# A change to a kernel

A Trainium2 kernel in raw Bass. Each change is traced through the code before it is run; then its result is given, and at the end why.

## The inputs

From the reference program:

~~~python
D_MODEL = 1024
BATCH = 1
SEQ = 512
DEPTH = 2
DEC_BATCH = 8
DEC_SEQ = 1
PAST_LEN = 512
PAGE_SIZE = 128
N_SB_LAYERS = (DEPTH + 1) // 2
N_RET_LAYERS = DEPTH // 2
SB_HEADS = 8
SB_HEAD_DIM = 64
SB_WIDTH = SB_HEADS * SB_HEAD_DIM
QBLOCK = 128
SB_BIAS_INIT = -6.0
POOL_WINDOWS = (2, 4, 8, 16)
POOL_GROUP = 128
POOL_WIDTH = len(POOL_WINDOWS) * POOL_GROUP
POOL_BUF = max(POOL_WINDOWS) - 1
EVEN_IN = 3 * SB_WIDTH + POOL_WIDTH
EVEN_MIX = SB_WIDTH + POOL_WIDTH
RET_HEADS = 4
RET_QK_DIM = 256
RET_V_DIM = 512
RET_QK_WIDTH = RET_HEADS * RET_QK_DIM
RET_V_WIDTH = RET_HEADS * RET_V_DIM
ODD_IN = 2 * RET_QK_WIDTH + 2 * RET_V_WIDTH
RET_CHUNK = 128
ROPE_BASE = 10000.0
D_FF = 2816
N_SUB = 3
NORM_EPS = 1e-6
kernel_name = 'hybrid_stickbreak_pool_retention_step'
_drawn_inputs = setup_inputs
def setup_inputs(seed: int = 0) -> dict:
    key = jax.random.key(seed)
    ks = jax.random.split(key, 22)
    f32 = jnp.float32
    n_pages = PAST_LEN // PAGE_SIZE
    n_used = DEC_BATCH * n_pages
    n_phys = n_used + max(1, n_used // 4)
    nrm = lambda k, shape, s: jax.random.normal(k, shape, f32) * s
    page_table = jax.random.permutation(ks[8], n_phys)[:n_used].reshape(DEC_BATCH, n_pages).astype(jnp.int32)
    return {
        'x_prompt': nrm(ks[0], (BATCH, SEQ, D_MODEL), 1.0),
        'x_sample': nrm(ks[1], (DEC_BATCH, DEC_SEQ, D_MODEL), 1.0),
        'c_prompt': nrm(ks[2], (BATCH, D_MODEL), 1.0),
        'c_sample': nrm(ks[3], (DEC_BATCH, D_MODEL), 1.0),
        'cache_k': nrm(ks[4], (N_SB_LAYERS, n_phys, PAGE_SIZE, SB_HEADS, SB_HEAD_DIM), 1.0),
        'cache_v': nrm(ks[5], (N_SB_LAYERS, n_phys, PAGE_SIZE, SB_HEADS, SB_HEAD_DIM), 1.0),
        'state_pool': nrm(ks[6], (N_SB_LAYERS, DEC_BATCH, POOL_BUF, POOL_WIDTH), 1.0),
        'state_ret': nrm(ks[7], (N_RET_LAYERS, DEC_BATCH, RET_HEADS, RET_QK_DIM, RET_V_DIM), 0.5),
        'page_table': page_table,
        'w_ada': nrm(ks[9], (DEPTH, D_MODEL, N_SUB * 3 * D_MODEL), 0.5 * D_MODEL ** -0.5),
        'b_ada': nrm(ks[10], (DEPTH, N_SUB * 3 * D_MODEL), 0.01),
        'norm_pre': 1.0 + nrm(ks[11], (DEPTH, N_SUB, D_MODEL), 0.05),
        'norm_post': 1.0 + nrm(ks[12], (DEPTH, N_SUB, D_MODEL), 0.05),
        'ffn_w_in': nrm(ks[13], (DEPTH, 2, D_MODEL, 2 * D_FF), D_MODEL ** -0.5),
        'ffn_w_out': nrm(ks[14], (DEPTH, 2, D_FF, D_MODEL), D_FF ** -0.5),
        'w_in_even': nrm(ks[15], (N_SB_LAYERS, D_MODEL, EVEN_IN), D_MODEL ** -0.5),
        'sb_bias': SB_BIAS_INIT + nrm(ks[21], (N_SB_LAYERS, SB_HEADS), 0.1),
        'pool_w': nrm(ks[16], (N_SB_LAYERS, len(POOL_WINDOWS), POOL_GROUP, POOL_GROUP), POOL_GROUP ** -0.5),
        'pool_scale': 1.0 + nrm(ks[17], (N_SB_LAYERS, POOL_WIDTH), 0.1),
        'w_out_even': nrm(ks[18], (N_SB_LAYERS, EVEN_MIX, D_MODEL), EVEN_MIX ** -0.5),
        'w_in_odd': nrm(ks[19], (N_RET_LAYERS, D_MODEL, ODD_IN), D_MODEL ** -0.5),
        'w_out_odd': nrm(ks[20], (N_RET_LAYERS, RET_V_WIDTH, D_MODEL), RET_V_WIDTH ** -0.5),
    }
def setup_inputs(seed=0):
    import zlib
    import numpy as np
    out = dict(_drawn_inputs(seed))
    spreads = {}
    factors = {'sb_bias': 8.0}
    for name, (base, spread) in spreads.items():
        noise = np.random.default_rng([zlib.crc32(name.encode()), seed]).standard_normal(out[name].shape)
        drawn = base * np.exp(spread * noise) if base else spread * noise
        out[name] = __import__('jax').numpy.asarray(drawn.astype(out[name].dtype))
    for name, factor in factors.items():
        out[name] = (out[name] * factor).astype(out[name].dtype)
    return out
~~~

## The kernel

This version passes the check below. Parts that the changes do not touch are left out, as marked.

~~~python
# ... lines 1 to 3 stand in the diff
F32 = mybir.dt.float32
F32R = mybir.dt.float32r
I32 = mybir.dt.int32
ACT = mybir.ActivationFunctionType
ALU = mybir.AluOpType
AX = mybir.AxisListType
P = 128
DM = 1024
SEQ = 512
NS = 8
KC = DM // P
HP = SEQ // 2
HS = NS // 2
HT = HP + HS
# ... lines 18 to 23 left out
PAGES = PAST // P
# ... lines 25 to 42 left out
WIDTH = {name: w for name, _, w in PLAN}
CHUNKS = 2 * 9 * KC
CGS = 32
# ... lines 46 to 49 left out
FIRST, SECOND, BOTH = slice(0, 1), slice(1, 2), slice(0, 2)
# ... lines 51 to 61 left out
POS, _p = {}, 0
for _name in ROWS:
    POS[_name] = _p
    _p += len(STEPS[_name])
TOTAL = _p
STAGE_OF = [name for name in ROWS for _ in STEPS[name]]
# ... lines 68 to 73 left out
    return sum(not kept(q) for q in range(p + 1))
# ... lines 75 to 115 left out
RAW_COUNT = [16 * sum(raw_slot(q) == raw_slot(p) for q in range(p + 1)) for p in range(TOTAL)]
def pairs_before(f):
    return sum(len(STEPS[f"in{g}"]) // 2 for g in range(f))
def outputs_in(b):
    return len(STEPS[OUTPUTS[b]]) // PARTS[OUTPUTS[b]]
def outputs_before(b):
    return sum(outputs_in(c) for c in range(b))
def acc_before(b):
    return sum(1 + outputs_in(c) for c in range(b))
def tail(name):
    return sum(hs == SECOND for _, hs in STEPS[name])
# ... lines 127 to 149 stand in the diff
ON_SCALAR[4, 1] = {"square0": 2.5, "square1": 3.5, "close": 5.5, "shift0": 7.5, "shift1": 8.5, "shift2": 8.5,
# ... lines 151 to 156 stand in the diff
    if b == 6:
        return 26 + x
    return 2 + 4 * (b - 1) + 2 * x + pre + (RH if b > 4 else 0)
FIRST_CUT = (0, 6, 12, 15, 16)
CG = 32
GROUPS = CHUNKS // KC
def ada_plan():
# ... lines 164 to 179 left out
    for b, name in enumerate(INPUTS):
# ... lines 181 to 188 left out
    last = CHUNKS - KC
# ... lines 190 to 238 left out
def decoder_step(nc, x_t, c_t, k_pages, v_pages, pool_past, ret_past, table, w_ada, b_ada, g_pre, g_post,
                 w_in, w_out, w_even, w_evout, w_odd, w_odout, bias_b, pool_w, pool_s, rope_c, rope_s, decay,
                 gammas, pool_r, rows, y_t, k_t, v_t, v_s, pool_p, pool_n, ret_p, ret_n):
    with ExitStack() as ctx:
# ... lines 243 to 256 left out
        X = sb("X", [KC, 2, HT])
        HH = sb("HH", [KC, 2, HT], F32R)
        low_at = top[0]
        HL = sb("HL", [KC, 2, HT], F32R)
        Y = at("Y", [KC, 2, HT], low_at)
# ... lines 262 to 279 left out
        ONES = sb("ONES", [P])
# ... lines 281 to 285 left out
        SQ = sb("SQ", [2, 2, HT])
        sg_at = top[0]
        SG = sb("SG", [2, 2, HT])
# ... lines 289 to 292 left out
        NT = sb("NT", [2, HT])
# ... lines 294 to 386 left out
        HHC, HLC = [HH[:, k] for k in range(KC)], [HL[:, k] for k in range(KC)]
# ... lines 388 to 396 left out
        PS = [ctx.enter_context(nc.psum_tensor(f"PS{i}", [P, 2, 512], F32)) for i in range(4)]
        ST = PS[2]
# ... lines 399 to 412 left out
        part_ok = [sem("part_ok_a"), sem("part_ok_b")]; folded = [sem("folded_a"), sem("folded_b")]
        var_ok = sem("var_ok"); ln_ok = sem("ln_ok"); exp_ok = sem("exp_ok"); newton = sem("newton")
        sum_done = [sem("sum_done_a"), sem("sum_done_b")]
        y_scaled = [sem("y_scaled_a"), sem("y_scaled_b")]; x_upd = [sem("x_upd_a"), sem("x_upd_b")]
        sq_ready = [sem("sq_ready_a"), sem("sq_ready_b")]; sq_used = [sem("sq_used_a"), sem("sq_used_b")]
# ... lines 418 to 436 left out
        def after(eng, s, n):
            if n > 0:
                eng.wait_ge(s, n)
        def even_sp(sp, load):
            for i in range(len(EV)):
                load("evin", i)
                if i == 3:
                    sp.wait_ge(unit_done, POS["evin"])
# ... lines 445 to 459 left out
        def even_pe(pe, products, ada_step, stats):
# ... lines 461 to 473 left out
            def values_past(q):
# ... lines 475 to 478 left out
                for p in range(PAGES):
                    for n in range(2):
                        b = 2 * q + n
                        c = p * P + 32 * (b % 4) + 8 * (b // 4)
                        last = nc.tensor.matmul(PS[3][32 * (b % 4):32 * (b % 4) + 8, 1, :], ZW[:, c:c + 8],
                                                PAGE[n][:, p, :], start=(p == 0), stop=(p == PAGES - 1),
                                                tile_position=(0, 32 * (b % 4)))
# ... lines 486 to 540 left out
            def values_unit(i, j):
                p = POS["evin"] + i
                at_ = weight_at(p)
# ... lines 544 to 658 left out
        def parts(p):
            if home_of(p) is not None:
                return HOME[home_of(p)][:, 0, :], HOME[home_of(p)][:, 1, :]
            at_, w = weight_at(p), WIDTH[STAGE_OF[p]]
# ... lines 663 to 665 left out
        def even_act(act, split_hi, evac_y, load_blocks, table, boundary):
# ... lines 667 to 687 left out
            def log(h):
                act.wait_ge(e_done, h + 1)
                nc.scalar.activation(SP[h % 4], SP[h % 4], ACT.Ln, bias=ONES[:, 0:1]).then_inc(l_done, 1)
# ... lines 691 to 693 left out
            for i, (r, hs) in enumerate(EV):
# ... lines 695 to 699 left out
                if r < 12:
                    act.wait_ge(unit_done, p + 1)
                    dst = UP[:, r, 16:16 + SEQ] if r < 4 else (QP, KP)[r // 4 - 1][:, r % 4, :]
                    nc.scalar.activation(halves(dst)[:, hs, :], PS[r % 2][:, hs, 0:HP], ACT.Copy).then_inc(ev_act, 1)
# ... lines 704 to 720 left out
            nc.scalar.activation(ZN[:, 1, :], ZN[:, 1, :], ACT.Ln, bias=ONES[:, 0:1]).then_inc(zn_act, 1)
            log(0)
            for tt in range(4):
                act.wait_ge(vt_done, tt + 1) if tt < 3 else act.wait_ge(unit_done, POS["evin"] + len(EV))
                nc.scalar.activation(VP[:, tt, :], PS[tt // 2][:, tt % 2, :], ACT.Copy).then_inc(vp_evac, 1)
# ... lines 726 to 732 left out
            def outputs(t):
                act.wait_ge(o_done, t + 1)
                nc.scalar.activation(OHC[t][:, :, 0:HP], halves(PS[2][:, t % 2, :]), ACT.Copy).then_inc(oh_ready, 1)
# ... lines 736 to 751 left out
            nc.scalar.activation(OHA[:, :, :, HP:HT], OS[:].rearrange("p t (a b) -> p t a b", a=2),
                                 ACT.Copy).then_inc(os_high, 1)
# ... lines 754 to 762 left out
        def even_dve(dve, split_lo, ada_evac, clear_acc, add_y, boundary):
            TREE = ((UP, UA), (UA, UB), (UB, UA), (UA, UB))
            def tree(g):
# ... lines 766 to 772 left out
                nc.vector.tensor_tensor(dst[:, g:4, lo:528], src[:, g:4, lo:528], src[:, g:4, lo - d:528 - d],
                                        ALU.add).then_inc(pool_step, 1)
# ... lines 775 to 822 left out
            def biased(h, j, src):
                nc.vector.tensor_scalar(ZS[h % 4][:, OFF[j]:OFF[j] + LEN[j]], src, HD ** -0.5, BIAS[:, h:h + 1],
                                        ALU.mult, ALU.add).then_inc(z_dve, 1)
            def softplus(h):
                dve.wait_ge(l_done, h + 1)
                dve.wait_ge(z_dve, 4 * h + 4 if h < 2 else sized_to(h // 2, h % 2))
                nc.vector.scalar_tensor_tensor(SP[h % 4], ZS[h % 4], 0.0, SP[h % 4], ALU.max,
                                               ALU.add).then_inc(sp_done, 1)
# ... lines 831 to 867 left out
            for i, (r, hs) in enumerate(EV):
# ... lines 869 to 901 left out
                if i == 26:
                    dve.wait_ge(kv_used, 4)
                    nc.vector.tensor_scalar(ZR[:], PS[2][:, 0, :], HD ** -0.5, BIAS[:, NS:NS + 1], ALU.mult,
                                            ALU.add).then_inc(zn_dve, 1)
# ... lines 906 to 909 left out
                if i == 27:
# ... lines 911 to 919 left out
                    nc.vector.scalar_tensor_tensor(ZN[:, 1, :], ZN[:, 0, :], 0.0, ZN[:, 1, :], ALU.max,
                                                   ALU.add).then_inc(zn_dve, 1)
                    softplus(0)
            dve.wait_ge(zn_pe, 2)
            dve.wait_ge(unit_done, POS["evin"] + len(EV))
# ... lines 925 to 972 left out
        def even_pool(pool):
# ... lines 974 to 978 left out
            def pages(src, b, n):
                for p in range(PAGES):
                    at_ = b * PAGES + p
# ... lines 982 to 984 left out
            pool.wait_ge(unit_done, POS["evin"])
# ... lines 986 to 1025 left out
        def odd_sp(sp, load):
            for i in range(len(OD)):
                load("odin", i)
                if i == 3:
                    sp.wait_ge(unit_done, POS["odin"])
# ... lines 1031 to 1044 left out
        def odd_pe(pe, products, ada_step, stats):
# ... lines 1046 to 1054 left out
            def cross(q):
                for n in range(4 * q, 4 * q + 4):
# ... lines 1057 to 1063 left out
                    nc.tensor.matmul(PS[3][CGS * j:CGS * j + CGS, 1, :], QM[:, d, CGS * b:CGS * b + CGS],
                                     STATE[n % NBUF], start=(b < 4 and d == 0), stop=(b >= 4 and d == 1),
                                     tile_position=(0, CGS * j)).then_inc(cross_done, 1)
# ... lines 1067 to 1129 left out
            def values(i, h, j, hs):
                p = POS["odin"] + i
                at_ = weight_at(p)
# ... lines 1133 to 1169 left out
            for i, (r, hs) in enumerate(OD):
# ... lines 1171 to 1176 left out
                else:
# ... lines 1178 to 1181 left out
                    elif what == "q" and hs == FIRST and j == 0:
                        pe.wait_ge(v_evac, 1)
                    elif what == "k":
                        pe.wait_ge(turn_half, 2 * m + 1) if j == 0 else pe.wait_ge(rot, 2 * m + 1)
                    elif what == "g" and hs == FIRST:
                        if j == 0:
                            pe.wait_ge(turn_half, 2)
                        elif j == 1:
# ... lines 1190 to 1192 left out
                    elif what == "g" and not full:
                        if j == 0:
                            pe.wait_ge(rot, 2 * m + 2)
                        elif j == 1:
# ... lines 1197 to 1199 left out
                    elif what == "g":
                        if h == 1 and j < 2:
                            pe.wait_ge(v_evac, 14 + 2 * j)
                        else:
                            pe.wait_ge(g_evac, 8 + 4 * (h - 1) + j - 1)
                    p = POS["odin"] + i
                    if full:
# ... lines 1207 to 1213 stand in the diff
                    else:
                        products(p, ps, HHC, HLC, 0, KC, hs, True, True, 4 if r == 0 and hs == SECOND else None)
                if hs == FIRST:
                    stats(4, 1, i)
                else:
                    side(place(i, 1))
            for i, (r, hs) in enumerate(STEPS["odout"]):
                q, n, part = i // 2, r // 2, r % 2
                if part == 0 and q >= 2:
# ... lines 1223 to 1226 left out
                if part == 0 and q == 1:
                    pe.wait_ge(g_evac, 20)
                products(POS["odout"] + i, PS[n % 2], OGHC, OGLC, 8 * part, 8, hs, part == 0, part == 1,
                         chunk_ok=ogl_ready if i < 2 else None)
                ada_step("odout", i)
                if hs == SECOND:
                    stats(5, 0, i - 16)
        def odd_act(act, split_hi, evac_y, rsqrt, load_blocks, table, boundary):
            def key_rows(h, b):
                act.wait_ge(kx_ready, h + 1)
                after(act, outer_done, PHASE * h + 8 * (b // 4 - 1) + 5 + b % 4)
                nc.scalar.activation(KMB[0:2 * CGS, b % 4, :], KX[0:2 * CGS, :].bitcast(F32), ACT.Copy,
                                     scale=ROWT[0:2 * CGS, 4 + b:5 + b]).then_inc(kmb_ready, 1)
            def bank(u):
# ... lines 1241 to 1250 left out
                elif what == "state":
                    after(act, rp_out, 32 * h)
                    act.wait_ge(bank_done, last_of(what, h, n))
                    nc.scalar.activation(RP[:, n, :], PS[2][:, 0, :], ACT.Copy).then_inc(bank_free, 1)
# ... lines 1255 to 1290 left out
            def high_out(c):
# ... lines 1292 to 1294 left out
                if c == 12:
                    act.wait_ge(unit_done, POS["odout"])
                nc.scalar.activation(OGHC[c], O32[:, c], ACT.Copy).then_inc(ogh_ready, 1)
# ... lines 1298 to 1306 left out
            for i, (r, hs) in enumerate(OD):
# ... lines 1308 to 1318 left out
                if what == "v" and j == 3:
                    tiles = range(2 * hs.start, 2 * hs.stop)
                    for tt in tiles:
                        if i == 3 and tt == 1:
                            boundary(4, 1, i - 0.5)
                        if tt + 1 < tiles.stop:
                            act.wait_ge(v_done, 1 if hs == FIRST else 2 if hs == SECOND else 3 * h + tt)
# ... lines 1326 to 1360 left out
        def odd_dve(dve, split_lo, ada_evac, clear_acc, add_y, refine, boundary):
# ... lines 1362 to 1405 left out
            def value_rows(h):
                dve.wait_ge(od_in, 64)
                dve.wait_ge(unit_done, POS["odin"] + (20 if h == 0 else OD_FULL + 8 * h))
# ... lines 1409 to 1418 left out
            def update(n):
# ... lines 1420 to 1422 left out
                nc.vector.scalar_tensor_tensor(STATE[n % NBUF], STATE[n % NBUF], GAMMA[h], PS[2][:, 1, :],
                                               ALU.mult, ALU.add).then_inc(st_new, 1)
            def center(h):
# ... lines 1426 to 1429 left out
                for t in range(4):
                    nc.vector.tensor_scalar(VR[:, t, :], VR[:, t, :], VM[:, 1, t:t + 1], None,
                                            ALU.add).then_inc(v_cent, 1)
            def add_square(h, e):
                dve.wait_ge(bank_free, last_of("mix", h, e))
                after(dve, sq_sum, 3 * h + e - 1)
                nc.vector.tensor_tensor(ACC[:, :, 0:HP], ACC[:, :, 0:HP], SQ[:, e % 2, :, 0:HP],
                                        ALU.add).then_inc(sq_sum, 1)
# ... lines 1438 to 1440 left out
            def rows_out(h):
# ... lines 1442 to 1448 left out
                nc.vector.tensor_scalar(XS[:, 8:9], XS[:, 7:8], 1.0, 1e-5, ALU.mult, ALU.add).then_inc(xv_ready, 1)
            def rows_norm(h):
# ... lines 1451 to 1456 left out
                nc.vector.scalar_tensor_tensor(f, t, 1.5, r, ALU.add, ALU.mult).then_inc(x_step, 1)
                dve.wait_ge(x_step, 5 * h + 5)
                nc.vector.tensor_scalar(XO[:], XO[:], XS[:, 6:7], f, ALU.subtract, ALU.mult).then_inc(xo_ready, 1)
            def bank(u):
# ... lines 1461 to 1479 left out
                elif what == "norm":
                    dve.wait_ge(bank_done, last_of(what, h, n))
                    nc.vector.tensor_scalar(VAR[:, :, 0:HP], halves(PS[2][:, 0, :]), 1.0 / RV, 1e-5, ALU.mult,
                                            ALU.add).then_inc(var_ok, 1)
# ... lines 1484 to 1570 left out
        def odd_pool(pool):
# ... lines 1572 to 1576 left out
            pool.wait_ge(lo_done, splits(POS["odin"] + AHEAD["odin"] - 1))
# ... lines 1578 to 1599 left out
        def _(sp):
# ... lines 1601 to 1634 left out
            for x, i, g, n in [(0, 0, 0, 4), (0, 1, 4, 4)] + [(1, i, g, n) for i, (g, n) in enumerate(LAST_PIECES)]:
                sp.wait_ge(x_upd[x], 10 + i + 1)
# ... lines 1637 to 1643 left out
        def _(pe):
            def ada_block(c, w):
# ... lines 1646 to 1648 left out
                for j in range(4):
                    last = nc.tensor.matmul(ADAP[CG * j:CG * j + CG, int(g == 1), 0:2 * P], CSP[:, k, :],
                                            w[:, 2 * P * j:2 * P * j + 2 * P], start=(k == 0), stop=(k == KC - 1),
                                            tile_position=(0, CG * j))
# ... lines 1653 to 1669 left out
            def fresh_products(p, ps, xh, xl, x, b, middle):
                high, low = parts(p)
                def part(w, src, g, start=False, stop=False):
# ... lines 1673 to 1689 left out
            def products(p, ps, xh, xl, k0, n, hs, first, last_k, b=None, chunk_ok=None, span=None, order=None,
                         ready=None, middle=None):
                high, low = parts(p)
                if b is not None:
                    fresh_products(p, ps, xh, xl, hs.start, b, middle)
                    return
                ks = order or range(*(span or (0, n)))
                pe.wait_ge(lo_done, splits(p))
                for i, k in enumerate(ks):
                    if chunk_ok is not None:
                        pe.wait_ge(chunk_ok, k0 + k + 1)
                    if ready is not None:
                        ready(k)
                    begin = first and i == 0 and (span is None or span[0] == 0)
                    end = last_k and i == len(ks) - 1 and (span is None or span[1] == n)
                    for t, (w, src) in enumerate(((high, xh), (high, xl), (low, xh))):
                        for x in range(hs.start, hs.stop):
                            last = nc.tensor.matmul(
                                ps[:, x, 0:HT], w[:, k * P:(k + 1) * P], src[k0 + k][:, x, :],
                                start=(begin and t == 0), stop=(end and t == 2))
                if span is None or span[1] == n:
                    last.then_inc(unit_done, 1)
            def stats(b, x, k):
                if b and k == tensor_slot(b, x, "sum"):
# ... lines 1714 to 1729 stand in the diff
            def ffn(f):
                b = SUB[f"out{f}"]
                name = f"in{f}"
                for i, (r, hs) in enumerate(STEPS[name]):
                    q = pairs_before(f) + i // 2
                    if r % 2 == 0:
                        after(pe, gate_evac, q)
                    else:
                        after(pe, up_evac, q)
# ... lines 1739 to 1748 stand in the diff
                    if hs == FIRST:
                        stats(b, 1, i)
                name = f"out{f}"
                pairs = [r // 2 for r, hs in STEPS[f"in{f}"][::2]]
                for i, (r, hs) in enumerate(STEPS[name]):
                    q, n, part = i // 2, r // 2, r % 2
                    if part == 0 and q == 0:
                        pe.wait_ge(gate_evac, pairs_before(f + 1))
                    if part == 0 and q == 1:
                        pe.wait_ge(up_evac, pairs_before(f + 1))
                    if part == 0 and q >= 2:
                        pe.wait_ge(y_act, outputs_before(b) + q - 1)
                        pe.wait_ge(y_dve, outputs_before(b) + q - 1)
                    if q == 0:
                        pe.wait_ge(gl_done, pairs_before(f) + pairs.index(10) + 1 if part == 0 else pairs_before(f + 1))
                    products(POS[name] + i, PS[n % 2], GHC, GLC, 11 * part, 11, hs, part == 0, part == 1)
                    ada_step(name, i)
                    if hs == SECOND:
                        stats(b + 1, 0, i - len(STEPS[name]) + tail(name))
            pe.wait_ge(silu_c, 1)
            pe.wait_ge(const_ok, 1)
            def first_blocks(q):
# ... lines 1771 to 1778 stand in the diff
            first_blocks(2)
            first_blocks(3)
            ada_turn(1)
            ffn(0)
            even_pe(pe, products, ada_step, stats)
            ffn(1)
            ffn(2)
            odd_pe(pe, products, ada_step, stats)
            ffn(3)
            pe.wait_ge(acc_step, acc_before(5) + outputs_in(5))
            nc.tensor.matmul(ST[:, 1, 0:HT], ONES[:], ACC[:, 1, :], start=True, stop=False)
            pe.wait_ge(sq_ready[1], 25)
            nc.tensor.matmul(ST[:, 1, 0:HT], ONES[:], SQ[:, (KC - 1) % 2, 1, :], start=False,
                             stop=True).then_inc(sum_done[1], 1)
        @block.scalar
        def _(act):
            def split_hi(p):
                if p < TOTAL and not kept(p):
                    w, from_ = WIDTH[STAGE_OF[p]], raw_at(p)
                    after(act, unit_done, WEIGHT_FREE[p])
                    act.wait_ge(raw_in[raw_slot(p)], RAW_COUNT[p])
                    nc.scalar.activation(parts(p)[0], RAW[:, from_:from_ + w], ACT.Copy).then_inc(hi_done, 1)
            def evac_y(name, i, q, n, hs):
# ... lines 1802 to 1804 left out
                act.wait_ge(unit_done, POS[name] + i + 1)
                squared = nc.scalar.activation(SQ[:, n % 2, hs], PS[n % 2][:, hs, 0:HT], ACT.Square)
                if q == outputs_in(5) - 1 and b == 5:
                    squared.then_inc(sq_ready[1], 1)
                nc.scalar.activation(Y[:, n, hs, 0:HP], PS[n % 2][:, hs, 0:HP], ACT.Copy,
# ... lines 1810 to 1814 left out
            def table(name):
                nc.scalar.preload_act_table_set(name)
            def rsqrt(r, xs, n=HT):
                act.wait_ge(var_ok, r + 1)
                nc.scalar.activation(RS[:, xs, 0:n], VAR[:, xs, 0:n], ACT.Ln).then_inc(ln_ok, 1)
                act.wait_ge(ln_ok, r + 1)
                nc.scalar.activation(RS[:, xs, 0:n], RS[:, xs, 0:n], ACT.Exp, scale=-0.5).then_inc(exp_ok, 1)
            def squares(b, x, n0):
                for n in range(n0, n0 + 2):
                    if b == 0:
# ... lines 1825 to 1831 stand in the diff
            def shift(b, x, chunks):
                act.wait_ge(mod_ready, 3 * b + 2)
                act.wait_ge(t_ready[x], 2 * b + chunks[0] // 4 + 1)
                for c in chunks:
                    nc.scalar.activation(Y[:, c, x, 0:HP], Y[:, c, x, 0:HP], ACT.Identity,
                                         bias=MOD[:, 24 * b + c, 0:1],
                                         scale=MOD[:, 24 * b + 8 + c, 0:1]).then_inc(h32_ready[x], 1)
            def high(b, x, g):
                act.wait_ge(samp[x], 2 * b + 2)
# ... lines 1841 to 1849 stand in the diff
                    rsqrt(root_index(b, x, 0), slice(x, x + 1))
                    if x and b in (2, 3, 5):
                        table(SILU_SET)
                if b == 6:
                    return
# ... lines 1855 to 1862 stand in the diff
                    rsqrt(root_index(b, x, 1), slice(x, x + 1))
                if k == at_.get("close"):
                    table(SILU_SET)
                if k == at_["shift0"]:
                    shift(b, x, range(0, 4))
                if k == at_["split0"]:
                    high(b, x, 0)
                if k == at_["shift1"] and (b, x) == (2, 0):
                    act.wait_ge(shifted, 8)
                    act.sem_inc(h32_ready[x], 4)
                elif k == at_["shift1"]:
                    shift(b, x, range(4, 6))
                if k == at_["shift2"] and (b, x) != (2, 0):
                    shift(b, x, range(6, 8))
                if k == at_["split1"]:
                    high(b, x, 1)
            def ffn(f):
                b = SUB[f"out{f}"]
                name = f"in{f}"
                for i, (r, hs) in enumerate(STEPS[name]):
                    p = POS[name] + i
# ... lines 1884 to 1887 left out
                    if hs == FIRST and i:
                        boundary(b, 1, i - 0.5)
                    if b and i == 0:
                        boundary(b, 1, 0)
                    if r % 2 == 0:
                        after(act, up_evac, q - 1)
                        act.wait_ge(unit_done, p + 1)
                        nc.scalar.activation(SG[:, s, hs], PS[0][:, hs, 0:HT], ACT.Silu).then_inc(gate_evac, 1)
                    else:
                        act.wait_ge(up_evac, q + 1)
                        nc.scalar.activation(GH[:, r // 2, hs], G32[:, s, hs], ACT.Copy).then_inc(gh_done, 1)
                    if hs == FIRST and (i or b == 0):
                        boundary(b, 1, i)
                table(ROOT_SET)
                name = f"out{f}"
                for i, (r, hs) in enumerate(STEPS[name]):
                    load_blocks(name, i)
                    split_hi(POS[name] + i + 2)
                    if hs == SECOND:
                        boundary(b + 1, 0, i - len(STEPS[name]) + tail(name) - 0.5)
                    if r % 2:
                        evac_y(name, i, i // 2, r // 2, hs)
                    if hs == SECOND:
                        boundary(b + 1, 0, i - len(STEPS[name]) + tail(name))
            act.wait_ge(c_in, 16)
            act.wait_ge(const_ok, 1)
            nc.scalar.activation(CSP[:, :, 0:NB], CS[:], ACT.Silu).then_inc(silu_c, 1)
            table(ROOT_SET)
            act.wait_ge(x_in, 16)
# ... lines 1917 to 1923 stand in the diff
            act.wait_ge(mod_ready, 2)
            for g in range(2):
                for c in (4 * g, 4 * g + 1):
                    nc.scalar.activation(Y[:, c, 0, 0:HP], Y[:, c, 0, 0:HP], ACT.Identity, bias=MOD[:, c, 0:1],
# ... lines 1928 to 1933 left out
            even_act(act, split_hi, evac_y, load_blocks, table, boundary)
            ffn(1)
            ffn(2)
            odd_act(act, split_hi, evac_y, rsqrt, load_blocks, table, boundary)
            ffn(3)
            boundary(6, 1, 0)
        @block.vector
        def _(dve):
# ... lines 1942 to 1948 left out
            def fill_mod(g):
# ... lines 1950 to 1954 left out
                nc.vector.tensor_tensor(dst, src, bias.to_broadcast([P, 4, 2, NB]), ALU.add).then_inc(mod_part, 1)
# ... lines 1956 to 1970 left out
            def add_y(name, i, q, n, hs):
# ... lines 1972 to 1978 left out
                if q < outputs_in(5) - 1 or b < 5:
                    dve.wait_ge(acc_step, acc_before(b) + 1 + q)
                    nc.vector.tensor_tensor(ACC[:, hs], ACC[:, hs], SQ[:, n % 2, hs], ALU.add).then_inc(acc_step, 1)
            def variance(x, n):
                nc.vector.tensor_scalar(VAR[:, x], ST[:, x, 0:HT], 1.0 / n, EPS, ALU.mult, ALU.add).then_inc(var_ok, 1)
            def refine(r, xs, n=HT):
# ... lines 1985 to 1990 left out
                nc.vector.scalar_tensor_tensor(rs, nt, 1.5, rs, ALU.add, ALU.mult).then_inc(newton, 1)
                dve.wait_ge(newton, 3 * r + 3)
            def scale_y(b, x, g):
                part = Y[:, 4 * g:4 * g + 4, x, :]
                nc.vector.tensor_tensor(part, part, RS[:, x:x + 1, :].to_broadcast([P, 4, HT]),
                                        ALU.mult).then_inc(y_scaled[x], 1)
            def add_x(b, x, g):
                dve.wait_ge(y_scaled[x], 2 * (b - 1) + g + 1)
                part = X[:, 4 * g:4 * g + 4, x, :]
                nc.vector.tensor_tensor(part, part, Y[:, 4 * g:4 * g + 4, x, :], ALU.add).then_inc(x_upd[x], 1)
# ... lines 2001 to 2003 left out
            def samples(b, x):
# ... lines 2005 to 2010 left out
                nc.vector.tensor_tensor(ys, ys, MOD[:, 24 * b:24 * b + 8, cols], ALU.add).then_inc(samp[x], 1)
            def shift(b, x, chunks):
                for c in chunks:
                    nc.vector.tensor_scalar(Y[:, c, x, 0:HP], Y[:, c, x, 0:HP], MOD[:, 24 * b + 8 + c, 0:1],
                                            MOD[:, 24 * b + c, 0:1], ALU.mult, ALU.add).then_inc(shifted, 1)
            def low(b, x, g):
                dve.wait_ge(hh_ready[x], 2 * b + g + 1)
# ... lines 2018 to 2023 stand in the diff
                    dve.wait_ge(sum_done[x], b)
                    variance(x, DM)
                if b and k == at_["refine_y"]:
                    refine(root_index(b, x, 0), slice(x, x + 1))
                for g in range(2):
                    if b and k == at_[f"scale{g}"]:
                        scale_y(b, x, g)
                    if b and k == at_[f"add{g}"]:
# ... lines 2032 to 2040 stand in the diff
                    if k == at_[f"norm{g}"]:
                        norm_x(b, x, g)
                if k == at_["norm1"]:
                    samples(b, x)
                if k == at_["shift1"] and (b, x) == (2, 0):
                    dve.wait_ge(t_ready[x], 2 * b + 2)
                    shift(b, x, range(4, 8))
                for g in range(2):
                    if k == at_[f"split{g}"]:
                        low(b, x, g)
            def ffn(f):
# ... lines 2052 to 2058 left out
                for i, (r, hs) in enumerate(STEPS[name]):
                    p = POS[name] + i
# ... lines 2061 to 2069 left out
                    if hs == FIRST:
                        boundary(b, 1, i)
# ... lines 2072 to 2075 left out
                for i, (r, hs) in enumerate(STEPS[name_out]):
                    split_lo(POS[name_out] + i + 2)
# ... lines 2078 to 2080 left out
                    if hs == SECOND:
                        boundary(b + 1, 0, i - len(STEPS[name_out]) + tail(name_out))
            nc.vector.memset(CSP[:], 0.0)
            nc.vector.memset(ONES[:], 1.0).then_inc(const_ok, 1)
# ... lines 2085 to 2090 left out
            nc.vector.tensor_scalar(sa1[:, :, 1, :], sa1[:, :, 1, :], 1.0, None, ALU.add)
            nc.vector.memset(sa2[:, :, 0, :], 1.0)
            nc.vector.tensor_copy(sa2[:, :, 1, :], gp)
            for s in range(6):
                last = nc.vector.tensor_scalar(sa2[:, s, 2, :], gq[:, s, :], 1.0 if s % 3 == 1 else 0.5, None,
# ... lines 2096 to 2102 stand in the diff
            evac_rows(0)
            fill_mod(0)
            evac_rows(1)
            fill_mod(1)
# ... lines 2107 to 2116 left out
            even_dve(dve, split_lo, ada_evac, clear_acc, add_y, boundary)
            ffn(1)
            ffn(2)
            odd_dve(dve, split_lo, ada_evac, clear_acc, add_y, refine, boundary)
            ffn(3)
            dve.wait_ge(sum_done[1], 6)
            variance(1, DM)
            refine(root_index(6, 1, 0), slice(1, 2))
            dve.wait_ge(y_dve, outputs_before(6))
            for i, (c, n) in enumerate(LAST_PIECES):
# ... lines 2127 to 2129 left out
                nc.vector.tensor_tensor(X[:, c:c + n, 1, :], X[:, c:c + n, 1, :], y, ALU.add).then_inc(x_upd[1], 1)
# ... lines 2131 to 2239 left out
~~~

## The check

Each version is built for the chip and then run in the instruction-level simulator with its race detector on. The run must end, and the outputs must be finite and agree with the reference within bounds. A version can fail by a data race, a semaphore race, a deadlock, NaN or inf, wrong values, a read of memory that it has not written, or a refusal by the build. The simulator fills memory that was never written with NaN and refuses most reads of bytes that still belong to an earlier tile. The race detector takes semaphore waits and drains, with what follows from them, as order. Queue order serves between TensorE's matmuls and transposes, except in the row-tile case below; on another engine it does not order a compute instruction's write after an earlier compute instruction's read, whatever the distance. It also counts as data races, when nothing orders them, two engines on one PSUM bank and 32-partition quadrant, reads included; two matmuls from different row tiles of one tiling mode into one bank and quadrant; and two Pool instructions in which different Q7 cores both read or both write the same 16 partitions, the cores being counted from each operand's start partition. A wait on an engine's compute instruction covers its earlier compute instructions. Most reads of SBUF or PSUM bytes last written under another tensor's name are refused, padding included.

## Change 1, to the kernel above

~~~diff
--- before.py
+++ after.py
@@ -1,3 +1,4 @@
+import math
 from contextlib import ExitStack
 import concourse.bass as bass
 from concourse import mybir
@@ -127,23 +128,23 @@
 SPAN = 10
 LAST_PIECES = ((0, 4), (4, 2), (6, 2))
 EVOUT_SPLITS = {q: q + 2 for q in range(8)} | {11: 16, 12: 17}
-PIECES = ("sum", "refine_y", "scale0", "add0", "square0", "scale1", "add1", "square1", "sum0", "sum1", "root",
+PIECES = ("sum", "refine_y", "scale0", "add0", "square0", "scale1", "add1", "square1", "root",
           "refine_x", "norm0", "norm1", "shift0", "shift1", "shift2", "split0", "split1")
-TIGHT = dict(zip(PIECES, (0, 1, 1, 2, 2, 3, 3, 3, 3, 4, 5, 6, 6, 7, 6, 7, 7, 8, 9)))
-KEPT8 = dict(zip(PIECES, (-1, -1, 0, 0, 1, 1, 1, 2, 2, 3, 3, 3, 4, 4, 5, 5, 5, 5, 6)))
-TAIL = dict(zip(PIECES, (0, 1, 1, 2, 2, 3, 4, 4, 4, 6, 7, 8, 8, 9, 9, 10, 10, 11, 12)))
-ROWS12 = dict(zip(PIECES, (0, 1, 1, 2, 2, 3, 3, 3, 4, 5, 6, 7, 7, 8, 8, 9, 9, 10, 11)))
-ROWS_ODD = dict(zip(PIECES, (0, 1, 1, 2, 2, 2, 3, 3, 3, 4, 5, 6, 7, 8, 8, 9, 9, 10, 11)))
-ROWS16 = dict(zip(PIECES, (0, 1, 2, 3, 3, 4, 5, 5, 5, 6, 7, 8, 9, 10, 10, 11, 13, 12, 14)))
-OPEN = dict(zip(PIECES, (0, 0, 0, 0, 0, 0, 0, 1, 1, 2, 3, 4, 5, 6, 6, 6, 8, 8, 10)))
+TIGHT = dict(zip(PIECES, (0, 1, 1, 2, 2, 3, 3, 3, 5, 6, 6, 7, 6, 7, 7, 8, 9)))
+KEPT8 = dict(zip(PIECES, (-1, -1, 0, 0, 1, 1, 1, 2, 3, 3, 4, 4, 5, 5, 5, 5, 6)))
+TAIL = dict(zip(PIECES, (0, 1, 1, 2, 2, 3, 4, 4, 7, 8, 8, 9, 9, 10, 10, 11, 12)))
+ROWS12 = dict(zip(PIECES, (0, 1, 1, 2, 2, 3, 3, 3, 6, 7, 7, 8, 8, 9, 9, 10, 11)))
+ROWS_ODD = dict(zip(PIECES, (0, 1, 1, 2, 2, 2, 3, 3, 5, 6, 7, 8, 8, 9, 9, 10, 11)))
+ROWS16 = dict(zip(PIECES, (0, 1, 2, 3, 3, 4, 5, 5, 7, 8, 9, 10, 10, 11, 13, 12, 14)))
+OPEN = dict(zip(PIECES, (0, 0, 0, 0, 0, 0, 0, 1, 3, 4, 5, 6, 6, 6, 8, 8, 10)))
 SLOTS = {(0, 0): TIGHT, (0, 1): OPEN, (1, 0): TAIL, (1, 1): ROWS12, (2, 0): KEPT8, (2, 1): ROWS16, (3, 0): TAIL,
          (3, 1): ROWS16, (4, 0): TAIL, (4, 1): ROWS_ODD, (5, 0): TAIL, (5, 1): ROWS16, (6, 0): TIGHT, (6, 1): TIGHT}
-ON_TENSOR = {(4, 1): {"sum0": 3.5, "root": 4.5}, (2, 0): {"sum": -0.5, "root": 3.5}}
-ON_TENSOR |= {(b, 1): {"sum": -0.5, "sum1": 6.5} for b in (2, 3, 5)}
-ON_SCALAR = {(b, 1): {"square0": 3.5, "square1": 5.5, "sum1": 6.5, "open": 6.5, "close": 7.5, "shift0": 9.5,
+ON_TENSOR = {(4, 1): {"root": 4.5}, (2, 0): {"sum": -0.5, "root": 3.5}}
+ON_TENSOR |= {(b, 1): {"sum": -0.5} for b in (2, 3, 5)}
+ON_SCALAR = {(b, 1): {"square0": 3.5, "square1": 5.5, "open": 6.5, "close": 7.5, "shift0": 9.5,
                       "shift1": 10.5, "split0": 11.5, "shift2": 12.5, "split1": 13.5} for b in (2, 3, 5)}
 ON_SCALAR |= {(b, 0): {"square0": 2.5, "square1": 4.5} for b in (1, 3, 4, 5)}
-ON_SCALAR[0, 1] = {"square0": 0.5, "square1": 1.5, "sum1": 2.5, "open": 2.5, "close": 3.5, "shift0": 5.5,
+ON_SCALAR[0, 1] = {"square0": 0.5, "square1": 1.5, "open": 2.5, "close": 3.5, "shift0": 5.5,
                    "shift1": 6.5, "split0": 7.5, "shift2": 8.5, "split1": 9.5}
 ON_SCALAR[1, 1] = {"square0": 2.5, "square1": 3.5, "root": 6.5, "shift1": 8.5, "shift2": 8.5, "split0": 9.5,
                    "split1": 10.5}
@@ -151,6 +152,8 @@
                    "split0": 9.5, "split1": 10.5}
 def tensor_slot(b, x, piece):
     return ON_TENSOR.get((b, x), {}).get(piece, SLOTS[b, x][piece])
+def added_at(b, x, g):
+    return math.ceil((SLOTS[b, x] | ON_SCALAR.get((b, x), {}))[f"square{g}"])
 def root_index(b, x, pre):
     if b == 0:
         return x
@@ -1207,7 +1210,7 @@
                         products(p, ps, HHC, HLC, 0, KC, hs, True, True, span=(0, 4))
                         side(place(i, 0))
                         products(p, ps, HHC, HLC, 0, KC, hs, True, True, span=(4, 8))
-                    elif hs == FIRST and i in (4, 5):
+                    elif hs == FIRST and i == 5:
                         products(p, ps, HHC, HLC, 0, KC, hs, True, True, span=(0, 4))
                         stats(4, 1, i - 0.5)
                         products(p, ps, HHC, HLC, 0, KC, hs, True, True, span=(4, 8))
@@ -1714,16 +1717,6 @@
                     pe.wait_ge(acc_step, acc_before(b - 1) + (9 if x == 0 else 1 + outputs_in(b - 1)))
                     nc.tensor.matmul(ST[:, x, 0:HT], ONES[:], ACC[:, x, :], start=True,
                                      stop=True).then_inc(sum_done[x], 1)
-                for g in range(2):
-                    if b < 6 and k == tensor_slot(b, x, f"sum{g}"):
-                        for n in (2 * g, 2 * g + 1):
-                            pe.wait_ge(sq_ready[x], 4 * b + n + 1)
-                            buf = (SQ, SG)[n % 2]
-                            for e in range(2):
-                                j = CG * (2 * (n % 2) + e)
-                                last = nc.tensor.matmul(ST[j:j + CG, x, 0:HT], ONES[:, 0:CG], buf[:, e, x, :],
-                                                        start=(g == 0), stop=(g == 1), tile_position=(0, j))
-                            last.then_inc(sq_used[x], 1)
                 if b < 6 and k == tensor_slot(b, x, "root"):
                     pe.wait_ge(part_ok[x], b + 1)
                     nc.tensor.matmul(ST[:, x, 0:HT], ONES[:], NT[:, x, :], start=True, stop=True).then_inc(folded[x], 1)
@@ -1739,10 +1732,6 @@
                     if hs == FIRST and b and i == 0:
                         products(POS[name] + i, PS[r % 2], HHC, HLC, 0, KC, hs, True, True, b,
                                  middle=lambda: stats(b, 1, -0.5))
-                    elif hs == FIRST and b and i == 7:
-                        products(POS[name] + i, PS[r % 2], HHC, HLC, 0, KC, hs, True, True, span=(0, 4))
-                        stats(b, 1, 6.5)
-                        products(POS[name] + i, PS[r % 2], HHC, HLC, 0, KC, hs, True, True, span=(4, 8))
                     else:
                         products(POS[name] + i, PS[r % 2], HHC, HLC, 0, KC, hs, True, True, b if r < 2 else None)
                     ada_step(name, i)
@@ -1771,8 +1760,7 @@
                 pe.wait_ge(first_in[q], 16)
                 for c in range(FIRST_CUT[q], FIRST_CUT[q + 1]):
                     ada_block(c, AFIRST[:, c, :])
-            for k in range(3, 6):
-                stats(0, 0, k)
+            stats(0, 0, 5)
             first_blocks(0)
             first_blocks(1)
             ada_turn(0)
@@ -1825,7 +1813,10 @@
                         act.wait_ge(x_in, 16 + 16 * x)
                     else:
                         act.wait_ge(x_upd[x], 2 * (b - 1) + n0 // 2 + 1)
-                    after(act, sq_used[x], 4 * b + n - 1)
+                    if n == 0:
+                        after(act, part_ok[x], b)
+                    if n >= 2:
+                        act.wait_ge(sq_used[x], 3 * b + n - 1)
                     buf = (SQ, SG)[n % 2]
                     nc.scalar.activation(buf[:, :, x, :], X[:, 2 * n:2 * n + 2, x, :],
                                          ACT.Square).then_inc(sq_ready[x], 1)
@@ -1841,9 +1832,6 @@
                 act.wait_ge(h32_ready[x], KC * b + 4 * g + 4)
                 nc.scalar.activation(HH[:, 4 * g:4 * g + 4, x, :], Y[:, 4 * g:4 * g + 4, x, :],
                                      ACT.Copy).then_inc(hh_ready[x], 1)
-            def gather_sums(b, x):
-                act.wait_ge(sq_used[x], 4 * b + 4)
-                nc.scalar.activation(NT[:, x, :], ST[:, x, 0:HT], ACT.Copy).then_inc(part_ok[x], 1)
             def boundary(b, x, k):
                 at_ = SLOTS[b, x] | ON_SCALAR.get((b, x), {})
                 if b and k == at_["sum"]:
@@ -1855,8 +1843,6 @@
                 for g in range(2):
                     if k == at_[f"square{g}"]:
                         squares(b, x, 2 * g)
-                if k == at_["sum1"]:
-                    gather_sums(b, x)
                 if k == at_.get("open"):
                     table(ROOT_SET)
                 if k == at_["root"]:
@@ -1917,7 +1903,6 @@
             squares(0, 0, 0)
             squares(0, 0, 2)
             act.wait_ge(sa_ok, 1)
-            gather_sums(0, 0)
             rsqrt(root_index(0, 0, 1), slice(0, 1))
             table(SILU_SET)
             split_hi(0)
@@ -2018,6 +2003,16 @@
                 nc.vector.tensor_tensor(HL[:, 4 * g:4 * g + 4, x, :], Y[:, 4 * g:4 * g + 4, x, :],
                                         HH[:, 4 * g:4 * g + 4, x, :].bitcast(F32),
                                         ALU.subtract).then_inc(h_ready[x], 1)
+            def add_squares(b, x, n):
+                if n > 1:
+                    dve.wait_ge(sq_used[x], 3 * b + n - 1)
+                dve.wait_ge(sq_ready[x], 4 * b + n + 1)
+                nc.vector.tensor_tensor(SQ[:, :, x, :], SQ[:, :, x, :], SG[:, :, x, :],
+                                        ALU.add).then_inc(sq_used[x], 1)
+            def fold_squares(b, x):
+                dve.wait_ge(sq_used[x], 3 * b + 3)
+                nc.vector.tensor_tensor(NT[:, x, :], SQ[:, 0, x, :], SQ[:, 1, x, :],
+                                        ALU.add).then_inc(part_ok[x], 1)
             def boundary(b, x, k):
                 at_ = SLOTS[b, x]
                 if b and k == at_["sum"]:
@@ -2032,9 +2027,15 @@
                         add_x(b, x, g)
                 if b == 6:
                     return
+                if k == added_at(b, x, 0):
+                    add_squares(b, x, 1)
+                if k == added_at(b, x, 1):
+                    add_squares(b, x, 2)
+                    add_squares(b, x, 3)
+                    fold_squares(b, x)
                 if k == at_["root"]:
                     dve.wait_ge(folded[x], b + 1)
-                    variance(x, CG * DM)
+                    variance(x, DM)
                 if k == at_["refine_x"]:
                     refine(root_index(b, x, 1), slice(x, x + 1))
                 for g in range(2):
@@ -2096,7 +2097,8 @@
                                                ALU.mult)
             last.then_inc(sa_ok, 1)
             dve.wait_ge(sa_ok, 1)
-            boundary(0, 0, 5)
+            for k in (2, 3, 5):
+                boundary(0, 0, k)
             refine(root_index(0, 0, 1), slice(0, 1))
             for g in range(2):
                 norm_x(0, 0, g)
~~~

### Trace

1. Hunks in order.
- `import math` is added.
- `PIECES` loses `sum0` and `sum1`, and the seven slot tuples lose entries 8 and 9. `ON_TENSOR` and `ON_SCALAR` lose their `sum0` and `sum1` keys.
- `added_at` rounds the scalar slot of `square{g}` up.
- odd_pe: the mid-product call at i=4 is removed.
- PE `stats`: the tiled `ST` matmuls on `SQ`/`SG`, with their `sq_ready` waits and `sq_used` increments, are removed.
- PE ffn: the i=7 split is removed. The start calls only `stats(0, 0, 5)`.
- ACT `squares`: new waits on `part_ok` and `sq_used`. `gather_sums` and its calls are removed.
- DVE: `add_squares` and `fold_squares` are added, writing `SQ` and `NT` and incrementing `sq_used` and `part_ok`. The divisor becomes `DM`.
- DVE start: `boundary(0, 0, k)` for k in 2, 3, 5.

2. Tuples. There are 17 names now. `ROWS16` has (0,1,2,3,3,4,5,5,7,8,9,10,10,11,13,12,14), which is 17 values, with root 7 and refine_x 8, as before. `TIGHT` has square0 2, square1 3, root 5. `KEPT8` has 1, 2, 3. No lookup of `sum0`, `sum1` or `gather_sums` is left in the printed lines, so the names resolve.

3. Does every `added_at` land on a k that DVE visits? (0,0) gives 2 and 3, both in the new start loop. (0,1) gives ceil(0.5)=1 and 2, root 3. (1,1) gives 3 and 4, root 6. (4,1) gives 3 and 4, with the PE root at 4.5 and the DVE root at 5. (2,1), (3,1) and (5,1) give 4 and 6, root 7. The TAIL x=0 cases give 3 and 5, root 7. (2,0) gives 1 and 2, root 3. All are integers ahead of root. The root call at 4.5 for (4,1) is still issued by `hs == FIRST and i == 5` with `i - 0.5`.

4. Can ACT and DVE wait on each other for ever? Take b=0, x=0. ACT writes n=0 and n=1 (`sq_ready` 2). n=2 waits `sq_used` >= 3*0+2-1 = 1. DVE at k=2 runs `add_squares(0,0,1)`, which waits `sq_ready` >= 2 and raises `sq_used` to 1. ACT writes n=2 (`sq_ready` 3). n=3 waits `sq_used` >= 2. DVE at k=3 runs add 2, waiting `sq_used` >= 1 and `sq_ready` >= 3, and sets 2. ACT writes n=3 (4). Add 3 waits 2 and 4 and sets 3. The fold waits 3 and sets `part_ok` to 1. PE `stats(0,0,5)` waits 1 and fills `folded`, which DVE at k=5 waits for. The sequence ends.

5. The same in a middle trip, b=2, x=1: n=0 waits `part_ok[1]` >= 2, set by the fold of b=1. n=2 waits 7, n=3 waits 8, add 2 waits 7, add 3 waits 8, fold waits 9. Last, b=5: 16, 17, 18. ACT's `x_upd` wait is met by `add_x`, which DVE issues in the same boundary or an earlier one, before `add_squares`. There is no cycle.

6. Races on `SQ` and `SG`. Rewriting `SQ` with n=0 for the next b comes after the fold's read by `after(act, part_ok[x], b)`. `SG` with n=1 follows on the same ACT queue behind that wait, and the fold itself waits on add 3, the last reader of `SG`. Rewriting `SQ` with n=2 comes after add 1 by `sq_used`; rewriting `SG` with n=3 comes after add 2. FFN writes to `SG` and `evac_y` writes to `SQ` on the same half come after ACT's `rsqrt`, whose `var_ok` wait follows the fold through `folded`. No unordered pair appears.

7. `NT`. Before the fold, `refine` uses `nt` on DVE and ends in `dve.wait_ge(newton, 3 * r + 3)`, which orders those accesses. The PE read of the previous `NT` is ordered by `folded`. The Trainium skill says the Vector engine's drain is not a data-visibility fence, so these semaphore waits matter; each in-place add has one on the preceding add, directly or through ACT.

8. `ST`. The removed matmuls were tiled over columns. The remaining root matmul writes `ST[:, x, 0:HT]` with start and stop both set. The earlier variance read of that bank precedes the square chain through `newton`, `y_scaled` and `x_upd`, then `sq_ready` and `part_ok`. PE and DVE stay ordered on the bank.

9. Divisor. The old partial sums were replicated over CG=32 rows per tile, so all-ones over 128 rows counted each 32 times, hence `CG * DM`. Now `NT` holds per-partition sums and `ONES` sums 128 of them once, so `DM` is the right divisor if `NT` holds all eight chunks.

10. Does it? The destination in `squares` stays `buf = (SQ, SG)[n % 2]`, an unchanged context line. n=0 goes to `SQ`, n=1 to `SG`, n=2 to `SQ` again, n=3 to `SG`. Write q_n for the square of chunks 2n and 2n+1.
- After n=0, 1: SQ=q0, SG=q1.
- Add 1: `SQ = SQ + SG` = q0+q1.
- n=2, released by exactly that increment: SQ=q2. The activation overwrites and does not accumulate; q0+q1 is gone.
- Add 2 (`sq_ready` 4b+3): SQ = q2 + SG. SG still holds q1, because n=3 waits for add 2. SQ = q1+q2.
- n=3: SG=q3. Add 3: SQ = q1+q2+q3.
- Fold: `NT` = q1+q2+q3 folded over the two slots.

11. So q0, chunks 0 and 1 of eight, never reaches the sum. Is there another line that adds it? The only other `SQ` consumer is the `ACC` addition in `add_y`, which serves the post-norm sum. Nothing printed restores it. The result does not depend on timing: the semaphores force this order.

12. Size. The variance becomes about 6/8 of its true value, so the pre-norm factor grows by about sqrt(4/3) = 1.155 in all six pre-norms, for both halves. Keys, values and pooled inputs inherit a scale error near 15 percent, far beyond rounding. Three positive squares keep the logarithm and exponential finite, so no NaN is expected.

13. Forecast. The synchronisation traces as closed and the operands are legal SBUF adds. The certain fault is the lost first pair of squares, on every schedule, giving finite wrong values. A missed race in left-out lines is only possible and ranks below it.

Verdict before the run: it gives wrong values (chance of passing: 3 in 100).

### Result

The version deadlocked.

~~~text
DeadlockException: Deadlock detected!
simulate(): machine quiescent with 14 timeline(s) still parked — deadlock:
  Core 0: DVE waits for ACT, ACT waits for DVE.
  Core 0: DVE is stuck at I-24828 (TensorTensor, kernel.py:1960): y_act (Sem129) is 10 and must be >= 11. ACT I-21167 (Activation, kernel.py:1797) would add 1, but comes 3 instructions after I-21162, where ACT is stuck; 80 more instructions would add to it.
  Core 0: ACT is stuck at I-21162 (Activation, kernel.py:1821): sq_used_a (Sem148) is 4 and must be >= 5. DVE I-24833 (TensorTensor, kernel.py:2010) would add 1, but comes 3 instructions after I-24828, where DVE is stuck; 13 more instructions would add to it.
  Core 0: PL is stuck at I-28073 (Memset, kernel.py:989): unit_done (Sem119) is 80 and must be >= 86. PE I-4595 (Matmult, kernel.py:1710) would add 1, but comes 34 instructions after I-4559, where PE is s
~~~

## Trying a fix

DVE's `add_y` needs `y_act` 11 and has 10; ACT needs `sq_used_a` 5 and has 4. The PL line is cut. Five is `3 * b + n - 1` at b=1, n=3: add 1 is done, add 2 missing. `ON_SCALAR` runs squares 2 and 3 at 4.5, before that step's `evac_y`, but `added_at` puts add 2 at k=5, after that step's `add_y`. So the new wait before n=3 closes a cycle that steps 4 and 5 deny; the FFN slots 1.5 and 5.5 likely do too. Step 10's loss of q0 stands behind it. A repair can free both buffers at the first add slot and keep the first pair's sum. `NT` can hold it folded; moving DVE slots would rest on left-out waits.

~~~diff
--- before.py
+++ after.py
@@ -1816,6 +1816,6 @@
                     if n == 0:
                         after(act, part_ok[x], b)
-                    if n >= 2:
-                        act.wait_ge(sq_used[x], 3 * b + n - 1)
+                    if n == 2:
+                        act.wait_ge(sq_used[x], 4 * b + 2)
                     buf = (SQ, SG)[n % 2]
                     nc.scalar.activation(buf[:, :, x, :], X[:, 2 * n:2 * n + 2, x, :],
@@ -2004,14 +2004,16 @@
                                         HH[:, 4 * g:4 * g + 4, x, :].bitcast(F32),
                                         ALU.subtract).then_inc(h_ready[x], 1)
-            def add_squares(b, x, n):
-                if n > 1:
-                    dve.wait_ge(sq_used[x], 3 * b + n - 1)
-                dve.wait_ge(sq_ready[x], 4 * b + n + 1)
+            def add_squares(b, x, g):
+                dve.wait_ge(sq_ready[x], 4 * b + 2 * g + 2)
                 nc.vector.tensor_tensor(SQ[:, :, x, :], SQ[:, :, x, :], SG[:, :, x, :],
                                         ALU.add).then_inc(sq_used[x], 1)
-            def fold_squares(b, x):
-                dve.wait_ge(sq_used[x], 3 * b + 3)
+            def fold_squares(b, x, g):
+                dve.wait_ge(sq_used[x], 4 * b + 2 * g + 1)
+                if g:
+                    nc.vector.tensor_tensor(SQ[:, 0, x, :], SQ[:, 0, x, :], NT[:, x, :],
+                                            ALU.add).then_inc(sq_used[x], 1)
+                    dve.wait_ge(sq_used[x], 4 * b + 4)
                 nc.vector.tensor_tensor(NT[:, x, :], SQ[:, 0, x, :], SQ[:, 1, x, :],
-                                        ALU.add).then_inc(part_ok[x], 1)
+                                        ALU.add).then_inc(part_ok[x] if g else sq_used[x], 1)
             def boundary(b, x, k):
                 at_ = SLOTS[b, x]
@@ -2028,10 +2030,8 @@
                 if b == 6:
                     return
-                if k == added_at(b, x, 0):
-                    add_squares(b, x, 1)
-                if k == added_at(b, x, 1):
-                    add_squares(b, x, 2)
-                    add_squares(b, x, 3)
-                    fold_squares(b, x)
+                for g in range(2):
+                    if k == added_at(b, x, g):
+                        add_squares(b, x, g)
+                        fold_squares(b, x, g)
                 if k == at_["root"]:
                     dve.wait_ge(folded[x], b + 1)
~~~

At b=1 the second pair of squares now waits only for the add and fold at k=3, which precede `evac_y` of step 5, so the cycle opens; n=3 needs no wait of its own. `NT` carries q0+q1 while `SQ` and `SG` take the second pair, so all eight chunks count. `sq_used` rises four per sub-block, each count waited for. The risk is the longer life of `NT`, or a left-out line using `SG`'s bytes. Chance of passing: 77 in 100.

The patched version passed the check.

The pass confirms the opened cycle and the complete sum; the patched version was not run on a chip. It cures both faults and keeps the adds on the Vector engine, at the price of one more addition per half in each sub-block (five instead of four) and a wait on the first fold before n=2. "Steps 4 and 5 deny" is too broad: step 4's b=0 sequence is true. That `add_y` holds the stuck wait rests on left-out lines. "The FFN slots 1.5 and 5.5 likely do too" is wrong for 1.5: that slot belongs to b=0, x=1 in `in0`, which both queues had finished before they stopped in `out0`. For 5.5 the run shows nothing, and left-out lines decide. "Waits only for the add and fold at k=3" leaves out the older `x_upd` wait, which `add_x` meets at k=4, also ahead of that step's `evac_y`.

## Why change 1 failed

An in-order queue with circular waits decides the case; it comes from the code and the message. The earlier kernel waited `4 * b + n - 1` on counts from PE's `sum0` matmuls, due at slot 4, so ACT at 4.5 needed no later add on DVE. A chip would hang too: ScalarE and VectorE queues are strict FIFO, and the Trainium skill names unsatisfiable semaphore waits as a cause of hangs. For the second fault, each Square activation replaces its destination, so a running sum that lies there has to be saved before the next write.

The trace in hindsight. Step 5 went wrong: "There is no cycle." It checked counts for b=2, x=1 and for b=5, and it never placed the `sq_used` waits among ACT's `evac_y` and DVE's `add_y`. Step 4 ran only b=0, x=0, where ACT's squares are issued with no `evac_y` between them. Step 3 listed `added_at` 3 and 5 for the TAIL cases but never compared 5 with ACT's 4.5. Step 13's "synchronisation traces as closed" falls with it. Its forecast of finite wrong values, and the verdict drawn from it, were also wrong, because the run never ended.

Step 10 holds by the code, and so does step 11's loss of q0, but step 11's "The only other `SQ` consumer" is false: PE's last matmul reads `SQ` too, for the final post-norm sum, and it does not restore q0. The line `buf = (SQ, SG)[n % 2]` overwrites q0+q1. That fault already acts in b=0, whose three adds ran, but the deadlock in b=1 stops the run before any output is compared. The patched version keeps that line and saves the first pair's sum in `NT` before n=2 is written.

To carry over. When a change makes one engine wait on another engine's product, list what each in-order queue must finish before that wait and before that product, at every place that issues them and not only in the start-up case.
